# A change to a kernel

A Trainium2 kernel in Tile. Each change is traced through the code before it is run; then its result is given, and at the end why.

## The inputs

From the reference program:

~~~python
D_MODEL = 1024
BATCH = 1
SEQ = 256
DEPTH = 1
N_HEADS = 8
HEAD_DIM = 64
ATTN_WIDTH = N_HEADS * HEAD_DIM
MOBA_BLOCK = 256
MOBA_TOPK = 3
Q_CHUNK = 64
ROPE_THETA = 500000.0
ROT_DIM = HEAD_DIM // 4
CONV_GROUPS = 8
CONV_WIDTH = 512
CONV_K = 3
D_FF = 2816
FFN_CONV_K = 3
GATE_WIDTH = 2 * D_MODEL
IN_WIDTH = 3 * ATTN_WIDTH + 3 * CONV_WIDTH + GATE_WIDTH
DEEPNORM_ALPHA = (2.0 * DEPTH) ** 0.25
DEEPNORM_BETA = (8.0 * DEPTH) ** -0.25
LN_EPS = 1e-5
kernel_name = "hybrid_moba_shortconv_convffn_deepnorm"
_drawn_inputs = setup_inputs
def setup_inputs(seed: int = 0) -> dict:
    key = jax.random.key(seed)
    ks = jax.random.split(key, 16)
    f32 = jnp.float32
    nrm = lambda k, shape, s: jax.random.normal(k, shape, f32) * s
    return {
        "x": jax.random.normal(ks[0], (BATCH, SEQ, D_MODEL), f32),
        "positions": jnp.broadcast_to(jnp.arange(SEQ, dtype=jnp.int32), (BATCH, SEQ)),
        "w_in": nrm(ks[1], (DEPTH, D_MODEL, IN_WIDTH), D_MODEL ** -0.5),
        "b_gate": nrm(ks[2], (DEPTH, GATE_WIDTH), 0.1),
        "w_attn_out": nrm(ks[3], (DEPTH, ATTN_WIDTH, D_MODEL), ATTN_WIDTH ** -0.5),
        "conv_w_mix": nrm(ks[4], (DEPTH, CONV_K, CONV_WIDTH), CONV_K ** -0.5),
        "w_conv_out": nrm(ks[5], (DEPTH, CONV_WIDTH, D_MODEL), CONV_WIDTH ** -0.5),
        "w_o": nrm(ks[6], (DEPTH, D_MODEL, D_MODEL), DEEPNORM_BETA * D_MODEL ** -0.5),
        "ln1_g": 1.0 + nrm(ks[7], (DEPTH, D_MODEL), 0.02),
        "ln1_b": nrm(ks[8], (DEPTH, D_MODEL), 0.02),
        "w_up": nrm(ks[9], (DEPTH, D_MODEL, 2 * D_FF), D_MODEL ** -0.5),
        "conv_w_ffn": nrm(ks[10], (DEPTH, FFN_CONV_K, 2 * D_FF), FFN_CONV_K ** -0.5),
        "w_down": nrm(ks[11], (DEPTH, D_FF, D_MODEL), DEEPNORM_BETA * D_FF ** -0.5),
        "ln2_g": 1.0 + nrm(ks[12], (DEPTH, D_MODEL), 0.02),
        "ln2_b": nrm(ks[13], (DEPTH, D_MODEL), 0.02),
    }
def setup_inputs(seed=0):
    import zlib
    import numpy as np
    out = dict(_drawn_inputs(seed))
    spreads = {}
    factors = {'b_gate': 5.188, 'ln1_g': 2.749, 'ln1_b': 2.867, 'ln2_g': 2.891, 'ln2_b': 2.747}
    for name, (base, spread) in spreads.items():
        noise = np.random.default_rng([zlib.crc32(name.encode()), seed]).standard_normal(out[name].shape)
        drawn = base * np.exp(spread * noise) if base else spread * noise
        out[name] = __import__('jax').numpy.asarray(drawn.astype(out[name].dtype))
    for name, factor in factors.items():
        out[name] = (out[name] * factor).astype(out[name].dtype)
    return out
~~~

## The kernel

This version passes the check below. Parts that the changes do not touch are left out, as marked.

~~~python
import math
from contextlib import ExitStack
import concourse.bass as bass
import concourse.tile as tile
from concourse import mybir
from concourse._compat import with_exitstack
F32 = mybir.dt.float32
F32R = mybir.dt.float32r
BF16 = mybir.dt.bfloat16
I32 = mybir.dt.int32
U16 = mybir.dt.uint16
AF = mybir.ActivationFunctionType
ALU = mybir.AluOpType
P = 128
S = 256
D = 1024
KT = D // P
H = 8
HD = 64
AW = 512
CW = 512
DFF = 2816
NP = DFF // P
ALPHA = 2.0 ** 0.25
EPS = 1e-5
SCALE = 1.0 / math.sqrt(HD)
NEG = -1e30
INV_FREQ = [1.0, 0.1939227432012558, 0.03760603070259094, 0.007292664609849453,
            0.0014142135623842478, 0.00027424818836152554, 5.318295734468848e-05,
            1.0313385246263351e-05]
TWO_PI = 6.283185307179586
PI_LO = 3.1415925
MAGIC = 12582912.0
def two_pi_parts(n, bits):
    parts, rest = [], TWO_PI
    for _ in range(n):
        e = math.floor(math.log2(rest))
        q = 2.0 ** (e - bits + 1)
        c = math.floor(rest / q) * q
        parts.append(c)
        rest -= c
    parts.append(rest)
    return parts
CHUNK = 2048
PIECES = {0: (0, 512, 1280, 1792), 1: (0, 768, 1792)}
OFF_B, OFF_C, OFF_H, OFF_G = 3 * AW, 3 * AW + CW, 3 * AW + 2 * CW, 3 * AW + 3 * CW
TAIL = 8
LAST = 4
ROW_BLOCKS = 9
def plan():
    chunks, units, first = [], [], {}
    def chunk(*us):
        c, off = len(chunks), 0
        chunks.append([])
        for k, n, blocks in us:
            chunks[c].append(len(units))
            units.append((c, off, k, n, blocks))
            off += k * n
        assert off <= CHUNK
    def mark(name):
        first[name] = len(units)
    def cols(w, c0):
        chunk(*[(8, P, [(w, 0, 8, c0 + u * P, c0 + (u + 1) * P)]) for u in range(2)])
    def rows(w, k):
        chunk(*[(1, D, [(w, k + u, k + u + 1, 0, D)]) for u in range(2)])
    mark("qkv")
# ... lines 67 to 104 left out
def transfers(chunks, units):
    out, at = [], 0
    for c, us in enumerate(chunks):
        end = units[us[-1]][1] + units[us[-1]][2] * units[us[-1]][3]
        cuts = PIECES.get(c, (0, end))
        assert cuts[-1] == end
        out.append([])
        for a, b in zip(cuts, cuts[1:]):
            out[c].append((a, b, at))
            at += P * (b - a)
    return out
@with_exitstack
def layer_kernel(ctx: ExitStack, tc: tile.TileContext, x, wpack, cpack, ln1_g, ln1_b, ln2_g, ln2_b, out):
    nc = tc.nc
    cst = ctx.enter_context(tc.tile_pool(name="cst", bufs=1))
    big = ctx.enter_context(tc.tile_pool(name="big", bufs=1))
    wp = ctx.enter_context(tc.tile_pool(name="wp", bufs=1))
    tmp = ctx.enter_context(tc.tile_pool(name="tmp", bufs=1))
    psum = ctx.enter_context(tc.tile_pool(name="psum", bufs=4, space=bass.MemoryType.PSUM))
    single = ExitStack()
    ps_pool = single.enter_context(tc.tile_pool(name="qk", bufs=2, space=bass.MemoryType.PSUM))
    ctx.enter_context(tc.manual_schedule())
    def acc_bank(name):
        return psum.tile([P, 512], F32, tag="acc", name=name)
    def ps_bank(name):
        return ps_pool.tile([P, 512], F32, tag="ps", name=name)
    def scratch(shape, name, bufs=None, tag="scr"):
        return tmp.tile(shape, F32, tag=tag, name=name, bufs=bufs or 6)
    halves = None
    xr = None
    RAW_BUFS, HL_BUFS = 3, 9
    RAW_HOMES = {3: "d8", 4: "e8", 5: "rows", 6: "x"}
    EARLY = RAW_BUFS + len(RAW_HOMES)
    chunks, plan_units, U = plan()
    blocks = transfers(chunks, plan_units)
    units = [dict(chunk=c, off=off, shape=(k, n), h=None, l=None) for c, off, k, n, _ in plan_units]
    raws = []
    XR_CHUNK = 26
    def issue_dma(c):
        nonlocal xr
        while len(raws) <= c and len(raws) < len(chunks):
            i = len(raws)
            if i in RAW_HOMES:
                t = big.tile([P, CHUNK], F32, tag=RAW_HOMES[i], name=f"raw{i}")
            else:
                t = wp.tile([P, CHUNK], F32, tag="raw", name=f"raw{i}", bufs=RAW_BUFS)
            raws.append(t)
            for a, b, off in blocks[i]:
                nc.sync.dma_start(t[:, a:b], wpack[off:off + P * (b - a)].rearrange("(p n) -> p n", p=P))
            if i == XR_CHUNK:
                xr = big.tile([P, 2, D], F32, tag="x", name="xr")
                nc.sync.dma_start(xr, x[0].rearrange("(t p) d -> p t d", p=P))
    LAST_UNITS = [U[("dn", i // 2)] + i % 2 for i in range(NP - LAST, NP)]
    rowsum = cst.tile([P, LAST], F32, name="rowsum")
    unread = []
    def alloc(u, part, tag):
        k, n = units[u]["shape"]
        units[u][part] = wp.tile([P, k, n], F32R, tag=tag, name=f"{tag}{u}", bufs=HL_BUFS)
    def split_start(u):
        issue_dma(units[u]["chunk"] + RAW_BUFS - 1)
        alloc(u, "h", "wh")
        alloc(u, "l", "wl")
        return units[u]["h"], units[u]["l"]
    def split_h(u):
        issue_dma(units[u]["chunk"] + RAW_BUFS - 1)
        alloc(u, "h", "wh")
        nc.scalar.activation(units[u]["h"], raw_of(u), AF.Copy)
        if u in LAST_UNITS:
            j = LAST_UNITS.index(u)
            if j == 0:
                unread.append(big.tile([P, LAST, 512], F32, tag="x", name="unread"))
            nc.scalar.activation(unread[0][:, j], raw_of(u)[:, 0, 512:D], AF.Copy, accum_out=rowsum[:, j:j + 1])
    def split_l(u):
        alloc(u, "l", "wl")
        nc.vector.tensor_tensor(units[u]["l"], raw_of(u), units[u]["h"].bitcast(F32), op=ALU.subtract)
    def raw_of(u):
        un = units[u]
        k, n = un["shape"]
        return raws[un["chunk"]][:, un["off"]:un["off"] + k * n].rearrange("p (k n) -> p k n", k=k)
    def split_part(u, k0, k1, eng=None):
        un = units[u]
        hl_split(un["h"][:, k0:k1], un["l"][:, k0:k1], raw_of(u)[:, k0:k1], eng)
    def split(u, eng=None):
        if u < len(units) and units[u]["h"] is None:
            split_start(u)
            split_part(u, 0, units[u]["shape"][0], eng)
        elif u < len(units) and units[u]["l"] is None:
            split_l(u)
    def low(l, src, h):
        nc.vector.tensor_tensor(l, src, h.bitcast(F32), op=ALU.subtract)
    def hl_split(h, l, src, eng=None):
        nc.scalar.activation(h, src, AF.Copy)
        (eng or nc.vector).tensor_tensor(l, src, h.bitcast(F32), op=ALU.subtract)
    ident = cst.tile([P, P], F32, name="ident")
# ... lines 199 to 203 left out
    def warm_up(n):
        some = nc.const_aps.tensor(1.0, (P, P), BF16)
        for i in range(n):
            nc.tensor.matmul(warm[:, 0:P], some, some, start=True, stop=True)
    warm_up(31)
    mask = cst.tile([P, 384], F32, name="mask")
# ... lines 210 to 215 left out
    MASK = [mask[:, 0:128], mask[:, 128:384]]
    PCOL = [slice(0, 128), slice(128, 384)]
    neghalf = cst.tile([P, 1], F32, name="neghalf")
    nc.gpsimd.memset(neghalf, -0.5)
    neghalf2 = cst.tile([P, 1], F32, name="neghalf2")
    ones32 = cst.tile([P, 2], F32, name="ones32")
    nc.gpsimd.memset(ones32, 1.0)
    ones = cst.tile([P, 2], F32R, name="ones")
    invf = cst.tile([P, 8], F32, name="invf")
    for i, f in enumerate(INV_FREQ):
        nc.gpsimd.memset(invf[:, i:i + 1], f)
    consts = cst.tile([P, 162], F32, name="consts")
    nc.sync.dma_start(consts, cpack)
    posi = consts[:, 160:162].bitcast(I32)
    xT = big.tile([P, KT, 2, S], F32R, tag="xT", name="xT")
    xh, xl = xT[:, :, 0], xT[:, :, 1]
    def w_ffn(tap, j):
        return consts[:, tap * 44 + j:tap * 44 + j + 1]
    def bias_gate(j):
        return consts[:, 132 + j:133 + j]
    def w_mix(tap, j):
        return consts[:, 148 + tap * 4 + j:149 + tap * 4 + j]
    cs = cst.tile([P, 2, 2, 8], F32, name="cs")
    RT = {}
    def rope_tables(part):
# ... lines 241 to 251 left out
        posf = cst.tile([P, 2], F32, name="posf")
        nc.vector.tensor_copy(posf, posi)
        ang = cst.tile([P, 2, 8], F32, name="ang")
        nc.vector.tensor_tensor(ang, posf[:, :, None].to_broadcast([P, 2, 8]),
                                invf[:, None, :].to_broadcast([P, 2, 8]), op=ALU.mult)
        n = RT["n"] = cst.tile([P, 2, 2, 8], F32, name="nrev")
        r = RT["r"] = cst.tile([P, 2, 2, 8], F32, name="rrem")
# ... lines 259 to 263 left out
    def mm3(o, ah, al, bh, bl, start, stop):
        nc.tensor.matmul(o, ah, bh, start=start, stop=False)
        nc.tensor.matmul(o, ah, bl, start=False, stop=False)
        nc.tensor.matmul(o, al, bh, start=False, stop=stop)
    def unit_rows(u, k0, banks, ah, al, first, last, ts=(0, 1)):
        un = units[u]
        nk = un["shape"][0]
        for t in ts:
            for k in range(nk):
                mm3(banks[t], ah[:, k0 + k, t * P:(t + 1) * P], al[:, k0 + k, t * P:(t + 1) * P],
                    un["h"][:, k, :], un["l"][:, k, :], first and k == 0, last and k == nk - 1)
    def cols_wide(u, bank, b, n0=0):
        un = units[u]
        for k in range(un["h"].shape[1]):
            nc.tensor.matmul(bank, un["h"][:, k, n0:n0 + P], b[:, k].rearrange("p a s -> p (a s)"), start=k == 0, stop=False)
    def cols_narrow(u, bank, b, n0=0):
        un = units[u]
        nk = un["l"].shape[1]
        for k in range(nk):
            nc.tensor.matmul(bank[:, 0:S], un["l"][:, k, n0:n0 + P], b[:, k, 0], start=False, stop=k == nk - 1)
    def cols_pair(u, second, banks, b):
        cols_wide(u, banks[-1], b)
        if second:
            cols_narrow(u - 1, banks[0], b)
            cols_narrow(u, banks[1], b)
    LA = 4
    QK = [ps_pool.tile([P, 2, AW], F32, tag="qk", name=f"qk{t}") for t in range(2)]
    qkH = qkHT = None
    qkT = big.tile([P, 2, 2, KT, P], F32R, tag="b16", name="qkT")
    vpt = big.tile([P, 3584], F32R, tag="c16", name="vpt")
    vp = vpt[:, 0:2048].rearrange("p (t g n) -> p t g n", t=2, g=4)
    PT = vpt[:, 2048:3584].rearrange("p (a j n) -> p a j n", a=2, j=2)
    aT = yT = None
    def qk_plain(t, m):
        nonlocal qkH
        if qkH is None:
            qkH = big.tile([P, 2, 2, 2 * AW], U16, tag="rows", name="qkH")
        src = QK[t][:, m].bitcast(U16).rearrange("p (h d w) -> p w h d", d=HD, w=2)
        dst = qkH[:, t].rearrange("p w (m h d) -> p w m h d", m=2, d=HD)
        nc.scalar.activation(dst[:, :, m, :, 16:HD], src[:, :, :, 16:HD], AF.Copy)
    def rope(t):
        xv = QK[t].rearrange("p a (h d) -> p (a h) d", d=HD)[:, :, 0:16].rearrange("p h (i f) -> p h i f", i=2)
        a = scratch([P, 16, 2, 8], f"ra{t}")
        b = scratch([P, 16, 2, 8], f"rb{t}")
        co = cs[:, 0, t][:, None, None, :].to_broadcast([P, 16, 2, 8])
        si = cs[:, 1, t][:, None, None, :].to_broadcast([P, 16, 2, 8])
        nc.vector.tensor_tensor(a, xv, co, op=ALU.mult)
        nc.vector.tensor_tensor(b, xv, si, op=ALU.mult)
        nc.vector.tensor_tensor(a[:, :, 0, :], a[:, :, 0, :], b[:, :, 1, :], op=ALU.subtract)
        nc.vector.tensor_tensor(a[:, :, 1, :], a[:, :, 1, :], b[:, :, 0, :], op=ALU.add)
        dst = qkH[:, t].rearrange("p w (h d) -> p w h d", d=HD)[:, :, :, 0:16]
        nc.vector.tensor_copy(dst, a.rearrange("p h i f -> p (h i f)").bitcast(U16).rearrange("p (h d w) -> p w h d", d=16, w=2))
    def qk_transpose(t):
        nonlocal qkHT
        if qkHT is None:
            qkHT = big.tile([P, 2, 16, P], U16, tag="x", name="qkHT")
        nc.sync.dma_start_transpose(qkHT[:, t], qkH[:, t].rearrange("p w n -> p (w n)"))
    QW = {}
    def qk_words(e, t):
        w = QW[e, t] = scratch([P, 2, S], f"qw{e}{t}", tag="pr", bufs=2)
        src = qkHT[:, t].rearrange("p (w m g) q -> p w m (g q)", w=2, m=2)[:, :, :, e * 256:(e + 1) * 256]
        dst = w.rearrange("p m n -> p (m n)").bitcast(U16)
        if STEPS["qwE"][2 * e + t]:
            nc.vector.tensor_copy(dst.rearrange("p (m n w) -> p w m n", m=2, w=2), src)
        else:
            nc.scalar.activation(dst.rearrange("p (m n w) -> p m n w", m=2, w=2), src.rearrange("p w m n -> p m n w"), AF.Copy)
    def qk_part(a, e, t):
        return qkT[:, a, t].rearrange("p (m g) q -> p m (g q)", m=2)[:, :, e * 256:(e + 1) * 256]
    def qk_h(e, t):
        nc.scalar.activation(qk_part(0, e, t), QW[e, t], AF.Copy)
    def qk_l(e, t):
        low(qk_part(1, e, t), QW[e, t], qk_part(0, e, t))
    SB, SM, PR = {}, {}, {}
# ... lines 337 to 349 left out
    def masked(p):
        st = tmp.tile([P, 16], F32, tag="st", name=f"st{p}", bufs=4)
        if p == 2:
            SM["late"] = big.tile([P, 2, 2, 384], F32, tag="rows", name="sm23")
# ... lines 354 to 362 left out
    def exps(p):
        sm, st = SM[p]
        for t in range(2):
            for j in range(2):
                i = 2 * t + j
                nc.scalar.activation(sm[:, j, PCOL[t]], sm[:, j, PCOL[t]], AF.Exp, bias=st[:, 4 + i:5 + i],
                                     accum_out=st[:, 8 + i:9 + i])
        PR[p] = (sm, st)
    def normalize(p):
        pr, st = PR[p]
        nc.vector.reciprocal(st[:, 12:16], st[:, 8:12])
        for t in range(2):
            for j in range(2):
                i = 2 * t + j
                nc.vector.tensor_scalar(pr[:, j, PCOL[t]], pr[:, j, PCOL[t]], st[:, 12 + i:13 + i], None, op0=ALU.mult)
    def words(p):
        return PR[p][0].rearrange("p j n -> p (j n)").bitcast(U16).rearrange("p (n h) -> p h n", h=2)
    def probs_halves(p):
        nonlocal halves
        if p == 0:
            halves = big.tile([P, 2, 1536], U16, tag="x", name="halves")
        nc.vector.tensor_copy(halves[:, 0].rearrange("p (h n) -> p h n", h=2), words(p))
    def probs_T(p):
        nc.sync.dma_start_transpose(halves[:, 1].rearrange("p (m q) -> p m q", q=P), halves[:, 0])
    def probs_words(p):
        src = halves[:, 1].rearrange("p (h n) -> p h n", h=2)
        if STEPS["wE"][p]:
            nc.vector.tensor_copy(words(p), src)
        else:
            nc.scalar.activation(words(p).rearrange("p h n -> p n h"), src.rearrange("p h n -> p n h"), AF.Copy)
    def probs_h(p):
        nc.scalar.activation(PT[:, 0], PR[p][0], AF.Copy)
    def probs_l(p):
        low(PT[:, 1], PR[p][0], PT[:, 0])
    def attend(p):
        o = PR[p, "o"] = ps_bank(f"av{p}").rearrange("p (j s) -> p j s", j=2)
        for j in range(2):
            js = slice(j * P, (j + 1) * P)
            for a in range(2):
                nc.tensor.matmul(o[:, j], vp[:, 0, p, js], PT[:, a, j, 0:256], start=a == 0, stop=False)
            for a in range(2):
                nc.tensor.matmul(o[:, j, P:S], vp[:, 1, p, js], PT[:, a, j, 256:384], start=False, stop=a == 1)
    def attend_out(p):
        c = PR[p, "c"] = scratch([P, 2, S], f"ac{p}")
        nc.scalar.activation(c[0:HD], PR[p, "o"][HD:P], AF.Copy)
    def attend_sum(p):
        c, o = PR[p, "c"], PR[p, "o"]
        nc.vector.tensor_tensor(c[HD:P, 0], o[0:HD, 1], c[0:HD, 1], op=ALU.add)
        nc.vector.tensor_tensor(c[0:HD, 0], o[0:HD, 0], c[0:HD, 0], op=ALU.add)
    def attend_h(p):
        nonlocal aT
        if aT is None:
            aT = big.tile([P, 4, 2, S], F32R, tag="d8", name="aT")
        nc.scalar.activation(aT[:, p, 0, :], PR[p, "c"][:, 0], AF.Copy)
    def attend_l(p):
        low(aT[:, p, 1, :], PR[p, "c"][:, 0], aT[:, p, 0, :])
    beside = {}
    def at(u, part, f, *a):
        beside.setdefault(u, {}).setdefault(part, []).append((f, a))
    def at_once(u, part, f, *a):
        beside.setdefault(u, {}).setdefault(part, []).insert(0, (f, a))
    done = {"h": 0, "l": 0}
    SPLIT_LAST = U[("up", 0)]
    def slot(u, products=None):
        if products:
            products()
        mine = beside.pop(u, {})
        for f, a in mine.get("pe", []) + mine.get("act", []):
            f(*a)
        ahead = AHEAD[u - C0] if 0 <= u - C0 < len(AHEAD) else (LA + 1, LA)
        while done["h"] <= min(u + ahead[0], SPLIT_LAST):
            if units[done["h"]]["h"] is None:
                split_h(done["h"])
            done["h"] += 1
        for f, a in mine.get("act2", []) + mine.get("first", []):
            f(*a)
        while done["l"] <= min(u + ahead[1], SPLIT_LAST):
            if units[done["l"]]["l"] is None:
                split_l(done["l"])
            done["l"] += 1
        for f, a in mine.get("dve", []):
            f(*a)
    def v_parts(t):
        o = vp[:, t].rearrange("p g (a d) -> p g a d", d=HD)
        return o[:, :, 0:4:2], o[:, :, 1:4:2], banks[2][t].rearrange("p (g j d) -> p g j d", g=4, j=2)
    def evac_v():
        for t in range(2):
            h, _, b = v_parts(t)
            nc.scalar.activation(h, b, AF.Copy)
    def v_low(t):
        h, l, b = v_parts(t)
        low(l, b, h)
    def open_ps():
        nonlocal ps_pool
        single.close()
        ps_pool = single.enter_context(tc.tile_pool(name="ps", bufs=4, space=bass.MemoryType.PSUM))
    C0 = U[OFF_H]
    STEPS = dict(vl=[3, 0],
# ... lines 461 to 495 left out
    AHEAD = list(zip(STEPS["lah"], STEPS["lal"]))
    def on(engine, step, f, *a):
        u, part = divmod(step, 2)
        at(C0 + u, (("act", "act2"), ("first", "dve"))[engine][part], f, *a)
    for t in range(2):
        at(C0, "first", rope, t)
        at(C0, "first", qk_transpose, t)
    for t in range(2):
        on(1, STEPS["vl"][t], v_low, t)
    at(C0 + 2, "first", open_ps)
    for i in range(4):
        on(STEPS["qwE"][i], STEPS["qw"][i], qk_words, i // 2, i % 2)
# ... lines 508 to 525 left out
    def x_split(k):
        issue_dma(max(k + RAW_BUFS - 1, min(k, RAW_BUFS) + EARLY - 1))
        if k == 1:
            nc.vector.tensor_copy(xh[:, k, :], raws[k][:, 0:S])
            low(xl[:, k, :], raws[k][:, 0:S], xh[:, k, :])
        else:
            hl_split(xh[:, k, :], xl[:, k, :], raws[k][:, 0:S])
    def qkv_split(k):
        if k < KT:
            x_split(k)
            u = U["qkv"] + 3 * k + 1
            if k < 3:
                split_start(u)
                split_part(u, 0, 1)
                split_part(u, 1, 2)
            split(u)
            split(u + 1)
    def qkv_weights(k, m):
        ua, ub = (units[U["qkv"] + 3 * k + 1 + e] for e in range(2))
        return (ub["h"][:, 0, :], ub["l"][:, 0, :]) if m == 2 else (ua["h"][:, m, :], ua["l"][:, m, :])
    banks = [[QK[t][:, m] for t in range(2)] for m in range(2)] + [[acc_bank(f"v{t}") for t in range(2)]]
    def qkv_passes(k, m, ts, ps):
        wh, wl = qkv_weights(k, m)
        for t in ts:
            for p in ps:
                nc.tensor.matmul(banks[m][t], (xl if p == 2 else xh)[:, k, t * P:(t + 1) * P], wl if p == 1 else wh,
                                 start=k == 0 and p == 0, stop=k == KT - 1 and p == 2)
    def low_last(k, m):
        for p in (0, 2, 1):
            qkv_passes(k, m, (0, 1), (p,))
    w0, wh0, wl0 = (a[:, 0] for a in (raw_of(1), *split_start(1)))
    def first_q(c, ps):
        cc = slice(c * 256, c * 256 + 256)
        for p in ps:
            for t in range(2):
                nc.tensor.matmul(banks[0][t][:, cc], (xl if p == 2 else xh)[:, 0, t * P:(t + 1) * P],
                                 (wl0 if p == 1 else wh0)[:, cc], start=c == 0 and p == 0, stop=False)
    issue_dma(EARLY - 1)
    nc.scalar.activation(xh[:, 0, :], raws[0][:, 0:S], AF.Copy)
    nc.vector.tensor_copy(wh0[:, 0:256], w0[:, 0:256])
    nc.vector.tensor_tensor(xl[:, 0, :], raws[0][:, 0:S], xh[:, 0, :].bitcast(F32), op=ALU.subtract)
    first_q(0, (0, 2))
    low(wl0[:, 0:256], w0[:, 0:256], wh0[:, 0:256])
    first_q(0, (1,))
    hl_split(wh0[:, 256:512], wl0[:, 256:512], w0[:, 256:512])
    first_q(1, (0, 2, 1))
    split_part(1, 1, 2)
    low_last(0, 1)
    w2, h2, l2 = (a[:, 0] for a in (raw_of(2), *split_start(2)))
    nc.scalar.activation(h2[:, 0:256], w2[:, 0:256], AF.Copy)
    nc.vector.tensor_copy(h2[:, 256:512], w2[:, 256:512])
    low(l2, w2, h2)
# ... lines 578 to 580 left out
    for k in range(1, KT):
        for m in range(3):
            if KT - 3 <= k < KT - 1 and m < 2:
                split(C0 + 2 * (k - KT + 3) + m)
            if k == 1:
# ... lines 586 to 588 left out
            elif m < 2:
# ... lines 590 to 592 left out
                qkv_passes(k, 2, (m,), (0, 1, 2))
            else:
                evac_v()
        qkv_split(k + 2)
        if 2 <= k <= 4:
            rope_tables(k - 2)
    done["h"] = done["l"] = C0 + 4
    CB = {}
    z16 = big.tile([P, 4096], U16, tag="e8", name="z16")
    b16 = big.tile([P, 4096], U16, tag="d8", name="b16")
    def planes(a):
        return a.rearrange("p (w n) -> p w n", w=2)
    def h_copy(t):
        CB["z", t] = scratch([P, 512], f"cz{t}")
        nc.scalar.activation(CB["z", t], CB["h"][t], AF.Copy)
    def z_mul(t):
        nc.vector.tensor_tensor(CB["z", t], CB["c"][t], CB["z", t], op=ALU.mult)
    def z_halves(t):
        dst, src = planes(z16[:, t * 1024:(t + 1) * 1024]), CB["z", t].bitcast(U16).rearrange("p (n w) -> p w n", w=2)
        if STEPS["zhE"][t]:
            nc.vector.tensor_copy(dst, src)
        else:
            nc.scalar.activation(dst, src, AF.Copy)
    def turn(t, a):
        nc.sync.dma_start_transpose(a[:, 2048:].rearrange("p (m t q) -> p m t q", t=2, q=P)[:, :, t], a[:, t * 1024:(t + 1) * 1024])
    def turned(a, pr):
        return planes(a[:, 2048:])[:, :, pr * 512:(pr + 1) * 512].rearrange("p w (e s) -> p w e s", e=2)
    def join(eng, dst, src):
        if eng:
            nc.vector.tensor_copy(dst, src)
        else:
            nc.scalar.activation(dst.rearrange("p w e s -> p e s w"), src.rearrange("p w e s -> p e s w"), AF.Copy)
    def conv1(pr):
        z = CB["z", "T", pr] = scratch([P, 2, S + 2], f"z{pr}", tag="z", bufs=1)
        nc.vector.memset(z[:, :, 0:2], 0.0)
        dst = z.rearrange("p e s -> p (e s)").bitcast(U16).rearrange("p (e s w) -> p w e s", e=2, w=2)[:, :, :, 2:S + 2]
        join(STEPS["c1E"][pr], dst, turned(z16, pr))
    def b_halves(t):
        nc.scalar.activation(planes(b16[:, t * 1024:(t + 1) * 1024]), CB["b"][t].bitcast(U16).rearrange("p (n w) -> p w n", w=2), AF.Copy)
        turn(t, b16)
    def b_words(pr):
        CB["b", pr] = scratch([P, 2, S], f"cb{pr}")
        dst = CB["b", pr].rearrange("p e s -> p (e s)").bitcast(U16).rearrange("p (e s w) -> p w e s", e=2, w=2)
        join(STEPS["bjE"][pr], dst, turned(b16, pr))
    def conv2_act(pr, e):
        if e == 0:
            CB["t", pr] = scratch([P, 2, S], f"ct{pr}")
        nc.scalar.activation(CB["t", pr][:, e], CB["z", "T", pr][:, e, 2:S + 2], AF.Copy, scale=w_mix(2, 2 * pr + e))
    def conv2_dve(pr, e):
        z, t = CB["z", "T", pr], CB["t", pr]
        for tap in (1, 0):
            nc.vector.scalar_tensor_tensor(t[:, e], z[:, e, tap:S + tap], w_mix(tap, 2 * pr + e), t[:, e],
                                           op0=ALU.mult, op1=ALU.add)
    def conv3(pr):
        t = CB["t", pr]
        nc.vector.tensor_tensor(t, CB["b", pr], t, op=ALU.mult)
    def conv4_act(pr):
        nonlocal yT
        if yT is None:
            yT = big.tile([P, 4, 2, S], F32R, tag="e8", name="yT")
        nc.scalar.activation(yT[:, 2 * pr:2 * pr + 2, 0, :], CB["t", pr], AF.Copy)
    def conv4_dve(pr):
        low(yT[:, 2 * pr:2 * pr + 2, 1, :], CB["t", pr], yT[:, 2 * pr:2 * pr + 2, 0, :])
# ... lines 656 to 670 left out
    GB = {}
    gates = None
    def gate_sum_act(j):
        g = GB["s", j] = scratch([P, S], f"gs{j}", tag="gs", bufs=3)
        nc.scalar.activation(g, GB[j][:, S:2 * S], AF.Copy)
    def gate_part(j):
        return gates[:, j % 8, j // 8, :]
    def gate_sum_dve(j):
        nonlocal gates
        if gates is None:
            gates = big.tile([P, 8, 2, S], F32, tag="b16", name="gates")
        nc.vector.tensor_tensor(gate_part(j), GB.pop(j)[:, 0:S], GB.pop(("s", j)), op=ALU.add)
    def gate(j):
        nc.scalar.activation(gate_part(j), gate_part(j), AF.Sigmoid, bias=bias_gate(j))
# ... lines 685 to 688 left out
    for j in range(16):
        on(0, STEPS["sg"][j], gate, j)
    def two_units(u, names, home=acc_bank):
        banks = []
        for e in range(2):
            banks.append(home(names[e]))
            slot(u + e, lambda: cols_pair(u + e, e == 1, banks, xT))
        return banks
    for nm, off in (("h", OFF_H), ("c", OFF_C), ("b", OFF_B)):
        CB[nm] = [acc_bank(f"{nm}{t}") for t in range(2)]
        for v in range(4):
            slot(U[off] + v, lambda: unit_rows(U[off] + v, 2 * v, CB[nm], xh, xl, v == 0, v == 3))
    for j in range(0, 16, 2):
        GB[j], GB[j + 1] = two_units(U[("g", 0)] + j, [f"g{j + e}" for e in range(2)], ps_bank if j in STEPS["ps"] else acc_bank)
    mT = big.tile([P, 2, KT, S], F32R, tag="c16", name="mT")
    single.close()
    pairs = ctx.enter_context(tc.tile_pool(name="pairs", bufs=2, space=bass.MemoryType.PSUM))
    def ps_pair(name):
        return pairs.tile([P, 2, 512], F32, tag="pair", name=name)
    M = {}
    def mix_act(i):
        t = M["t", i] = scratch([P, 2, S], f"m{i}")
        nc.scalar.activation(t, M[i][:, :, S:2 * S], AF.Copy)
    def mix_sum(i):
        t = M["t", i]
        nc.vector.tensor_tensor(t, M.pop(i)[:, :, 0:S], t, op=ALU.add)
    def mix_dve(i):
        t = M["t", i]
        nc.vector.tensor_tensor(t, gates[:, i], t, op=ALU.mult)
        nc.gpsimd.tensor_tensor(t[:, 0], t[:, 0], t[:, 1], op=ALU.add)
    def mix_h(i):
        nc.scalar.activation(mT[:, 0, i, :], M["t", i][:, 0], AF.Copy)
    def mix_l(i):
        low(mT[:, 1, i, :], M.pop(("t", i))[:, 0], mT[:, 0, i, :])
    Y0 = U[("ao", 0)]
    def mixed(i):
        M[i] = ps_pair(f"y{i}")
        half, e, n0 = i // 4, i // 2 % 2, i % 2 * P
        parts = [(U[("co", half)] + e, M[i][:, 1], yT, n0), (U[("ao", half)] + e, M[i][:, 0], aT, n0)]
        if i == 0:
            for part in parts:
                cols_wide(*part)
                cols_narrow(*part)
        else:
            for f in (cols_wide, cols_narrow):
                for part in parts:
                    f(*part)
    for i in range(8):
        at(Y0 + i + 1, "act", mix_act, i)
        at(Y0 + i + 1, "first" if i else "dve", mix_sum, i)
        at(Y0 + i + 1, "dve", mix_dve, i)
    for i in range(8):
# ... lines 741 to 744 left out
    ln1 = big.tile([P, 2, D], F32, tag="d8", name="ln1")
    for i, g in enumerate((ln1_g, ln1_b)):
        nc.gpsimd.dma_start(ln1[:, i, :], bass.AP(tensor=g.tensor, offset=g.offset, ap=[[0, P], [1, D]]))
    def norm_stats(r, stats, pieces):
        mv = tmp.tile([P, 4], F32, tag="mv", name="mv", bufs=4)
        nc.vector.bn_aggr(mv[:, 0:2], stats[:, 0:pieces, :])
        nc.gpsimd.tensor_tensor(mv[:, 3:4], mv[:, 1:2], neghalf, op=ALU.pow)
        return mv
    def norm_apply(o, r, mv, g, b):
        nc.vector.scalar_tensor_tensor(o, r, mv[:, 0:1], g, op0=ALU.subtract, op1=ALU.mult)
        nc.vector.scalar_tensor_tensor(o, o, mv[:, 3:4], b, op0=ALU.mult, op1=ALU.add)
    x1 = big.tile([P, 2, D], F32, tag="rows", name="x1")
    x1T = big.tile([P, KT, 2, S], F32R, tag="xT", name="x1T")
    def with_eps(stats):
        nc.vector.tensor_scalar(stats[:, 0, 2:3], stats[:, 0, 2:3], EPS * D, None, op0=ALU.add)
    def residual(t, nh, bank, res, r, stats, piece, c0, c1):
        nc.vector.scalar_tensor_tensor(r[:, c0:c1], res[:, t, c0:c1], ALPHA, bank[:, c0 - nh * 512:c1 - nh * 512],
                                       op0=ALU.mult, op1=ALU.add)
        nc.vector.bn_stats(stats[:, piece, :], r[:, c0:c1])
        if piece == 0:
            with_eps(stats)
    def norm1(t, r, stats):
        mv = norm_stats(r, stats, 2)
        for c in range(2):
            cc = slice(c * 512, (c + 1) * 512)
            norm_apply(x1[:, t, cc], r[:, cc], mv, ln1[:, 0, cc], ln1[:, 1, cc])
    def wo_rows(k, t, banks, nhs=(0, 1)):
        un = units[U["wo"] + k]
        for nh in nhs:
            mm3(banks[nh], mT[:, 0, k, t * P:(t + 1) * P], mT[:, 1, k, t * P:(t + 1) * P],
                un["h"][:, 0, nh * 512:(nh + 1) * 512], un["l"][:, 0, nh * 512:(nh + 1) * 512], k == 0, k == 7)
    r1 = [xr[:, t] for t in range(2)]
    st1 = [tmp.tile([P, 4, 6], F32, tag="stats", name=f"stats{t}", bufs=2) for t in range(2)]
    banks = [acc_bank(f"o0{nh}") for nh in range(2)]
    for k in range(8):
        slot(U["wo"] + k, lambda: wo_rows(k, 0, banks))
    for nh in range(2):
        residual(0, nh, banks[nh], xr, r1[0], st1[0], nh, nh * 512, nh * 512 + 512)
    norm1(0, r1[0], st1[0])
    nc.scalar.activation(neghalf2, neghalf, AF.Silu)
    nc.scalar.activation(ones, ones32, AF.Copy)
    banks = [acc_bank(f"o1{nh}") for nh in range(2)]
    for k in range(4):
        wo_rows(k, 1, banks)
        if k < 3:
            split(U[("up", 0)] + 1 + k)
    for k in range(4, 8):
        wo_rows(k, 1, banks, (0,))
    def x1_transpose(t, cs=(0, 1)):
        for c in cs:
            b = acc_bank(f"x1t{t}{c}")
            for j in range(4):
                nc.tensor.transpose(b[:, j * P:(j + 1) * P], x1[:, t, (4 * c + j) * P:(4 * c + j + 1) * P], ident)
            hl_split(x1T[:, 4 * c:4 * c + 4, 0, t * P:(t + 1) * P], x1T[:, 4 * c:4 * c + 4, 1, t * P:(t + 1) * P],
                     b.rearrange("p (j t) -> p j t", j=4))
    ln2 = big.tile([P, 2, D], F32, tag="e8", name="ln2")
    for i, g in enumerate((ln2_g, ln2_b)):
        nc.gpsimd.dma_start(ln2[:, i, :], bass.AP(tensor=g.tensor, offset=g.offset, ap=[[0, P], [1, D]]))
    FT = {}
    PB = {}
    def f_tile(i):
        g = i // 8
        if g not in FT:
            FT[g] = big.tile([P, 8, 2, S], F32R, tag=("b16", "c16", "b16")[g], name=f"f{g}")
        return FT[g][:, i % 8]
    def ffn0_act(i):
        PB["b", i] = scratch([P, 2, S], f"fb{i}")
        nc.scalar.activation(PB["b", i], PB[i][:, :, S:2 * S], AF.Copy)
    def ffn0_dve(i):
        both = PB.pop(("b", i))
        nc.vector.tensor_tensor(both, PB[i][:, :, 0:S], both, op=ALU.add)
        PB[i] = both.rearrange("p a t -> p (a t)")
    def ffn1_act(i):
        PB["c", i] = [scratch([P, S], f"fc{i}_{a}", tag="fc", bufs=4) for a in range(2)]
        for a, j in ((0, i), (1, NP + i)):
            nc.scalar.activation(PB["c", i][a], PB[i][:, a * S:(a + 1) * S], AF.Copy, scale=w_ffn(2, j))
    def ffn1_dve(i):
        pb = PB[i]
        for a, j in ((0, i), (1, NP + i)):
            c = PB["c", i][a]
            nc.vector.scalar_tensor_tensor(c[:, 1:S], pb[:, a * S:a * S + S - 1], w_ffn(1, j), c[:, 1:S],
                                           op0=ALU.mult, op1=ALU.add)
            nc.vector.scalar_tensor_tensor(c[:, 2:S], pb[:, a * S:a * S + S - 2], w_ffn(0, j), c[:, 2:S],
                                           op0=ALU.mult, op1=ALU.add)
    def ffn2_act(i):
        PB["s", i] = scratch([P, S], f"fs{i}")
        nc.scalar.activation(PB["s", i], PB["c", i][0], AF.Silu)
    def ffn2_dve(i):
        PB["f", i] = scratch([P, S], f"ff{i}")
        nc.vector.tensor_tensor(PB["f", i], PB.pop(("s", i)), PB.pop(("c", i))[1], op=ALU.mult)
    def ffn3_act(i):
        nc.scalar.activation(f_tile(i)[:, 0, :], PB["f", i], AF.Copy)
    def ffn3_dve(i):
        ft = f_tile(i)
        nc.vector.tensor_tensor(ft[:, 1, :], PB.pop(("f", i)), ft[:, 0, :].bitcast(F32), op=ALU.subtract)
    UT = {}
    def rows_halves(c, t):
        if c not in UT:
            UT[c] = big.tile([P, 4096], U16, tag="d8", name=f"up16_{c}")
        half = UT[c][:, t * 1024:(t + 1) * 1024]
        nc.scalar.activation(half.rearrange("p (w n) -> p w n", w=2),
                             PB["rows", c][t].bitcast(U16).rearrange("p (n w) -> p w n", w=2), AF.Copy)
        turned = UT[c][:, 2048:4096].rearrange("p (m t q) -> p m t q", t=2, q=P)
        nc.sync.dma_start_transpose(turned[:, :, t], half)
    def rows_words(c, i, eng):
        PB[2 * c + i] = scratch([P, 512], f"pb{2 * c + i}")
        src = UT[c][:, 2048:4096].rearrange("p (w i n) -> p i w n", w=2, i=2)[:, i]
        if eng:
            nc.vector.tensor_copy(PB[2 * c + i].bitcast(U16).rearrange("p (n w) -> p w n", w=2), src)
        else:
            nc.scalar.activation(PB[2 * c + i].bitcast(U16).rearrange("p (n w) -> p n w", w=2), src.rearrange("p w n -> p n w"),
                                 AF.Copy)
    def nothing(*_):
        pass
    def words_act(i):
        if JOIN[i] == 0:
            rows_words(i // 2, i % 2, 0)
    def words_dve(i):
        if JOIN[i] == 1:
            rows_words(i // 2, i % 2, 1)
    def rows_act(c):
        for t in range(2):
            rows_halves(c, t)
    JOIN = {i: 1 for i in range(2 * ROW_BLOCKS)}
    FFN = ((ffn0_act, ffn0_dve), (ffn1_act, ffn1_dve), (ffn2_act, ffn2_dve), (ffn3_act, ffn3_dve),
           (rows_act, nothing), (words_act, words_dve))
    residual(1, 0, banks[0], xr, r1[1], st1[1], 0, 0, 512)
    x1_transpose(0)
    for k in range(4, 8):
        wo_rows(k, 1, banks, (1,))
    residual(1, 1, banks[1], xr, r1[1], st1[1], 1, 512, 1024)
    norm1(1, r1[1], st1[1])
    u0 = U[("up", 0)]
    def block_rows(c, v, t, bank):
        unit_rows(U[("up", c)] + v, 2 * v, {t: bank}, x1T[:, :, 0], x1T[:, :, 1], v == 0, v == 3, ts=(t,))
    def up0_rows(t):
        bank = acc_bank("up0_1") if t else ps_pair("up0_0")[:, 0]
        for v in range(4):
            if t == 0 and v == 3:
                x1_transpose(1, (0,))
            block_rows(0, v, t, bank)
        return bank
    issue_dma(units[u0 + 4]["chunk"] + RAW_BUFS - 1)
    PB["rows", 0] = [up0_rows(0)]
    x1_transpose(1, (1,))
    rows_halves(0, 0)
    for v in range(4, 8):
        split(u0 + v)
    PB["rows", 0].append(up0_rows(1))
    rows_halves(0, 1)
    dacc = [[acc_bank(f"d{t}{nh}") for nh in range(2)] for t in range(2)]
    def down(i, ts=(0, 1), nhs=(0, 1)):
        un = units[U[("dn", i // 2)] + i % 2]
        ft = f_tile(i)
        for t in ts:
            for nh in nhs:
                mm3(dacc[t][nh], ft[:, 0, t * P:(t + 1) * P], ft[:, 1, t * P:(t + 1) * P],
                    un["h"][:, 0, nh * 512:(nh + 1) * 512], un["l"][:, 0, nh * 512:(nh + 1) * 512],
                    i == 0, i == (NP - 1 if t == 0 else NP - LAST - 1 if nh else NP - TAIL - 1))
    def down_on(i, bank, c0, c1):
        un = units[U[("dn", i // 2)] + i % 2]
        ft = f_tile(i)
        for a, w in ((0, "h"), (0, "l"), (1, "h")):
            nc.tensor.matmul(bank, ft[:, a, P:2 * P], un[w][:, 0, c0:c1], start=False, stop=a == 1 and i == NP - 1,
                             skip_group_check=True)
    seq = []
    for c in range(1, NP // 2):
        down_units = [("d", d, U[("dn", d // 2)] + d % 2) for d in (2 * c - 4, 2 * c - 3) if 0 <= d < NP - TAIL]
        if c < ROW_BLOCKS:
            seq.extend([("u", (c, v), U[("up", c)] + v) for v in range(4)])
            seq.extend(down_units)
        else:
            for e in range(2):
                seq.extend([("g", 2 * c + e, U[("up", c)] + e), ("v", 2 * c + e, U[("up", c)] + 2 + e)])
                seq.extend(down_units[e:e + 1])
    tail_from = len(seq)
    for d in range(NP - TAIL, NP):
        seq.append(("t", d, U[("dn", d // 2)] + d % 2))
    steps = {}
    def step(k, *stages):
        steps.setdefault(k, []).extend(stages)
    def tile_steps(k, i):
        for st in (1, 2, 3):
            step(k + st, (st, i))
    for k, (kind, i, u) in enumerate(seq):
        if kind == "u" and i[1] == 3:
            step(k, (4, i[0]))
            for e in range(2):
                step(k + 3 + e, (5, 2 * i[0] + e))
                tile_steps(k + 3 + e, 2 * i[0] + e)
        elif kind == "v":
            step(k, (0, i))
            tile_steps(k, i)
    for i in range(2):
        step(1 + i, (5, i))
        tile_steps(1 + i, i)
    done = {"h": u0 + 8 - seq[0][2], "l": u0 + 8 - seq[0][2]}
    def slot(k, stages):
        for st, i in stages:
            FFN[st][0](i)
        la = LA if k < 20 else LA + 1
        while done["h"] < min(len(seq), k + la + 2):
            split_h(seq[done["h"]][2])
            done["h"] += 1
        while done["l"] < min(len(seq), k + la + 1):
            split_l(seq[done["l"]][2])
            done["l"] += 1
        for st, i in stages:
            FFN[st][1](i)
    for k, (kind, i, u) in enumerate(seq[:tail_from]):
        if kind == "u":
            c, v = i
            if v == 0:
                pair = ps_pair(f"u{c}")
                PB["rows", c] = [pair[:, t] for t in range(2)]
            for t in range(2):
                block_rows(c, v, t, pair[:, t])
        elif kind == "g":
            pair, first_unit = ps_pair(f"pb{i}"), u
            cols_wide(u, pair[:, 0], x1T)
        elif kind == "v":
            cols_wide(u, pair[:, 1], x1T)
            cols_narrow(first_unit, pair[:, 0], x1T)
            cols_narrow(u, pair[:, 1], x1T)
            PB[i] = pair
        else:
            down(i)
        slot(k, steps.pop(k, []))
    late = {NP - 4: (0,), NP - 3: (0,), NP - 2: (0,), NP - 1: ()}
    for k in range(TAIL):
        i = NP - TAIL + k
        if k < TAIL - LAST:
            down(i, (0,))
            down(i, (1,), (1,))
        else:
            down(i, (0,), late[i])
        slot(tail_from + k, steps.pop(tail_from + k, []))
    for i, nh in ((NP - 4, 1), (NP - 3, 1), (NP - 1, 0), (NP - 2, 1), (NP - 1, 1)):
        down(i, (0,), (nh,))
    assert not steps
    sums = tmp.tile([P, 8], F32, tag="sums", name="sums", bufs=1)
    def seed(c, o, bank, cc):
        nc.vector.scalar_tensor_tensor(o, x1[:, 1, cc], ALPHA, bank, op0=ALU.mult, op1=ALU.add,
                                       accum_out=sums[:, c:c + 1] if c else None)
    cols3 = (slice(0, 512), slice(512, 768), slice(768, D))
    seed(0, dacc[1][0], dacc[1][0], cols3[0])
    pairs = [ps_pair(f"e{c}") for c in range(2)]
    tail_banks = (dacc[1][0], *(pair[:, 0, 0:256] for pair in pairs))
    fs = big.tile([P, LAST, 2, P], F32, tag="d8", name="fs")
    for j in range(LAST):
        nc.scalar.activation(fs[:, j], f_tile(NP - LAST + j)[:, :, P:2 * P].bitcast(F32), AF.Copy, scale=rowsum[:, j:j + 1])
    def fs_add(a, b):
        nc.gpsimd.tensor_tensor(a, a, b, op=ALU.add)
# ... lines 998 to 1001 left out
    fsr = big.tile([P, 2, P], F32R, tag="xT", name="fsr")
    for c in (1, 2):
        seed(c, tail_banks[c], dacc[1][1][:, 256 * c - 256:256 * c], cols3[c])
    r0 = x1[:, 0]
    stats = tmp.tile([P, 4, 6], F32, tag="stats", name="rstats", bufs=2)
    for nh in range(2):
        residual(0, nh, dacc[0][nh], x1, r0, stats, nh, nh * 512, nh * 512 + 512)
    mv = norm_stats(r0, stats, 2)
    hl_split(fsr[:, 0], fsr[:, 1], fs[:, 0, 0])
    nc.vector.tensor_tensor(sums[:, 3:4], sums[:, 1:2], sums[:, 2:3], op=ALU.add)
    for c in range(2):
        cc = slice(c * 512, (c + 1) * 512)
        norm_apply(r0[:, cc], r0[:, cc], mv, ln2[:, 0, cc], ln2[:, 1, cc])
        for a in range(0, P, P // 2):
            nc.sync.dma_start(out[0, a:a + P // 2, cc], r0[a:a + P // 2, cc])
    mean = acc_bank("mean")
    for i in range(NP - TAIL, NP):
        down_on(i, tail_banks[0], 0, 512)
        if i == NP - 2:
            for part_hl in range(2):
                nc.tensor.matmul(mean[:, 0:2], fsr[:, part_hl], ones, start=part_hl == 0, stop=part_hl == 1)
    for c in (1, 2):
        for i in range(NP - LAST, NP):
            down_on(i, tail_banks[c], cols3[c].start, cols3[c].stop)
    nc.vector.tensor_scalar(sums[:, 5:6], mean[:, 0:1], sums[:, 3:4], -1.0 / D, op0=ALU.add, op1=ALU.mult)
    res = wp.tile([P, CHUNK], F32, tag="raw", name="res", bufs=RAW_BUFS)
    stats = tmp.tile([P, 4, 6], F32, tag="stats", name="rstats1", bufs=2)
    mv = tmp.tile([P, 4], F32, tag="mv", name="mv", bufs=4)
    def scaled(c):
        nc.vector.scalar_tensor_tensor(res[:, cols3[c]], tail_banks[c], sums[:, 4:5], ln2[:, 0, cols3[c]],
                                       op0=ALU.add, op1=ALU.mult)
    for piece, bank in enumerate((tail_banks[0][:, 0:256], tail_banks[0][:, 256:512], *tail_banks[1:])):
        nc.vector.bn_stats(stats[:, piece, :], bank)
        if piece == 1:
            nc.vector.bn_aggr(mv[:, 0:2], stats[:, 0:2, :])
            nc.vector.tensor_scalar(sums[:, 4:5], mv[:, 0:1], -512.0 / D, sums[:, 5:6], op0=ALU.mult, op1=ALU.add)
            with_eps(stats)
        if piece in (1, 2):
            scaled(piece - 1)
    nc.vector.bn_aggr(mv[:, 0:2], stats)
    nc.gpsimd.tensor_tensor(mv[:, 3:4], mv[:, 1:2], neghalf, op=ALU.pow)
    scaled(2)
    for cc in (slice(0, 256), slice(256, 640), slice(640, D)):
        nc.vector.scalar_tensor_tensor(res[:, cc], res[:, cc], mv[:, 3:4], ln2[:, 1, cc], op0=ALU.mult, op1=ALU.add)
        nc.sync.dma_start(out[0, P:2 * P, cc], res[:, cc])
_INS = ['x', 'ln1_g', 'ln1_b', 'ln2_g', 'ln2_b']
def packed(inputs):
# ... lines 1049 to 1052 left out
    chunks, units, _ = plan()
    rows = np.zeros((len(chunks), P, CHUNK), np.float32)
    for c, off, k, n, blocks in units:
        for w, k0, k1, c0, c1 in blocks:
            m = (k1 - k0) * (c1 - c0)
            rows[c, :, off:off + m] = mats[w][k0 * P:k1 * P, c0:c1].reshape(k1 - k0, P, c1 - c0).transpose(1, 0, 2).reshape(P, m)
            off += m
    wpack = np.concatenate([rows[c, :, a:b].ravel() for c, cuts in enumerate(transfers(chunks, units)) for a, b, _ in cuts])
    cpack = np.concatenate([f["conv_w_ffn"][0].reshape(3, 2 * NP, P).transpose(2, 0, 1).reshape(P, 6 * NP),
                            f["b_gate"][0].reshape(16, P).T,
                            f["conv_w_mix"][0].reshape(3, 4, P).transpose(2, 0, 1).reshape(P, 12),
                            f["positions"][0].astype(np.int32).reshape(2, P).T.copy().view(np.float32)], axis=1)
    return dict(wpack=wpack, cpack=np.ascontiguousarray(cpack))
def kernel(**inputs):
    import numpy as np
# ... lines 1068 to 1071 left out
    for name, a in {**{n: np.ascontiguousarray(inputs[n]) for n in _INS}, **packed(inputs)}.items():
        arrays[f"in_{name}"] = a
        aps[name] = nc.dram_tensor(f"in_{name}", a.shape, mybir.dt.from_np(a.dtype), kind="ExternalInput").ap()
    o = nc.dram_tensor("out_0", (1, S, D), F32, kind="ExternalOutput").ap()
    with tile.TileContext(nc) as tc:
        layer_kernel(tc, *(aps[n] for n in ("x", "wpack", "cpack", "ln1_g", "ln1_b", "ln2_g", "ln2_b")), o)
    r = run_bass_kernel_spmd(nc, [arrays], core_ids=[0])
    return r.results[0]["out_0"]
~~~

## The check

Each version is built for the chip and then run in the instruction-level simulator with its race detector on. The run must end, and the outputs must be finite and agree with the reference within bounds. A version can fail by a data race, a semaphore race, a deadlock, NaN or inf, wrong values, a read of memory that it has not written, or a refusal by the build. The simulator fills memory that was never written with NaN and refuses most reads of bytes that still belong to an earlier tile. Tile gives a tile its slot at its first write; tiles of one tag take their slots in the order in which the code first writes them, while other ready work may be reordered; a deadlock over slots is found when the kernel is built.

## Change 1, to the kernel above

~~~diff
--- before.py
+++ after.py
@@ -840,7 +840,7 @@
     UT = {}
     def rows_halves(c, t):
         if c not in UT:
-            UT[c] = big.tile([P, 4096], U16, tag="d8", name=f"up16_{c}")
+            UT[c] = big.tile([P, 4096], U16, tag="d8" if c % 2 else "x", name=f"up16_{c}")
         half = UT[c][:, t * 1024:(t + 1) * 1024]
         nc.scalar.activation(half.rearrange("p (w n) -> p w n", w=2),
                              PB["rows", c][t].bitcast(U16).rearrange("p (n w) -> p w n", w=2), AF.Copy)
@@ -873,25 +873,61 @@
     for k in range(4, 8):
         wo_rows(k, 1, banks, (1,))
     residual(1, 1, banks[1], xr, r1[1], st1[1], 1, 512, 1024)
-    norm1(1, r1[1], st1[1])
     u0 = U[("up", 0)]
+    def high(u):
+        alloc(u, "h", "wh")
+        nc.scalar.activation(units[u]["h"], raw_of(u), AF.Copy)
+    issue_dma(units[u0 + 4]["chunk"] + RAW_BUFS - 1)
+    for v in range(4, 7):
+        high(u0 + v)
+    x1w = big.tile([P, 3, D], F32, tag="c16", name="x1w")
+    x1H, x1HT = (x1w[:, i].bitcast(U16).rearrange("p (c n) -> p c n", c=2) for i in range(2))
+    mv = norm_stats(r1[1], st1[1], 2)
+    for c in range(2):
+        cc = slice(c * 512, (c + 1) * 512)
+        norm_apply(x1[:, 1, cc], r1[1][:, cc], mv, ln1[:, 0, cc], ln1[:, 1, cc])
+        nc.scalar.activation(x1H[:, c].rearrange("p (w n) -> p w n", w=2),
+                             x1[:, 1, cc].bitcast(U16).rearrange("p (n w) -> p w n", w=2), AF.Copy)
+        nc.sync.dma_start_transpose(x1HT[:, c].rearrange("p (m q) -> p m q", q=P), x1H[:, c])
+    high(u0 + 7)
+    for v in range(4, 8):
+        split_l(u0 + v)
+    def x1_words(c):
+        w32 = x1w[:, 2, c * 512:(c + 1) * 512]
+        if (1, 1)[c]:
+            nc.scalar.activation(w32.bitcast(U16).rearrange("p (n w) -> p n w", w=2),
+                                 x1HT[:, c].rearrange("p (w n) -> p n w", w=2), AF.Copy)
+        else:
+            nc.vector.tensor_copy(w32.bitcast(U16).rearrange("p (n w) -> p w n", w=2),
+                                  x1HT[:, c].rearrange("p (w n) -> p w n", w=2))
+        hl_split(x1T[:, 4 * c:4 * c + 4, 0, P:2 * P], x1T[:, 4 * c:4 * c + 4, 1, P:2 * P],
+                 w32.rearrange("p (j t) -> p j t", j=4))
     def block_rows(c, v, t, bank):
         unit_rows(U[("up", c)] + v, 2 * v, {t: bank}, x1T[:, :, 0], x1T[:, :, 1], v == 0, v == 3, ts=(t,))
-    def up0_rows(t):
-        bank = acc_bank("up0_1") if t else ps_pair("up0_0")[:, 0]
+    first = [ps_pair(f"u{c}") for c in range(2)]
+    for c in range(2):
+        PB["rows", c] = [first[c][:, t] for t in range(2)]
+    for v in range(4):
+        block_rows(0, v, 0, first[0][:, 0])
+    rows_halves(0, 0)
+    for part in ("h", "l"):
         for v in range(4):
-            if t == 0 and v == 3:
-                x1_transpose(1, (0,))
-            block_rows(0, v, t, bank)
-        return bank
-    issue_dma(units[u0 + 4]["chunk"] + RAW_BUFS - 1)
-    PB["rows", 0] = [up0_rows(0)]
-    x1_transpose(1, (1,))
-    rows_halves(0, 0)
-    for v in range(4, 8):
+            un = units[u0 + 4 + v]
+            for k in range(2):
+                for row in (0, 1) if part == "h" else (0,):
+                    nc.tensor.matmul(first[1][:, 0], x1T[:, 2 * v + k, row, 0:P], un[part][:, k, :],
+                                     start=part == "h" and v == k == row == 0, stop=part == "l" and v == 3 and k == 1)
+    for c in range(2):
+        x1_words(c)
+    rows_halves(1, 0)
+    for v in range(4):
+        block_rows(0, v, 1, first[0][:, 1])
+    for v in range(8, 12):
         split(u0 + v)
-    PB["rows", 0].append(up0_rows(1))
     rows_halves(0, 1)
+    for v in range(4):
+        block_rows(1, v, 1, first[1][:, 1])
+    rows_halves(1, 1)
     dacc = [[acc_bank(f"d{t}{nh}") for nh in range(2)] for t in range(2)]
     def down(i, ts=(0, 1), nhs=(0, 1)):
         un = units[U[("dn", i // 2)] + i % 2]
@@ -908,7 +944,7 @@
             nc.tensor.matmul(bank, ft[:, a, P:2 * P], un[w][:, 0, c0:c1], start=False, stop=a == 1 and i == NP - 1,
                              skip_group_check=True)
     seq = []
-    for c in range(1, NP // 2):
+    for c in range(2, NP // 2):
         down_units = [("d", d, U[("dn", d // 2)] + d % 2) for d in (2 * c - 4, 2 * c - 3) if 0 <= d < NP - TAIL]
         if c < ROW_BLOCKS:
             seq.extend([("u", (c, v), U[("up", c)] + v) for v in range(4)])
@@ -935,10 +971,10 @@
         elif kind == "v":
             step(k, (0, i))
             tile_steps(k, i)
-    for i in range(2):
-        step(1 + i, (5, i))
-        tile_steps(1 + i, i)
-    done = {"h": u0 + 8 - seq[0][2], "l": u0 + 8 - seq[0][2]}
+    for i in range(4):
+        step(i, (5, i))
+        tile_steps(i, i)
+    done = {"h": u0 + 12 - seq[0][2], "l": u0 + 12 - seq[0][2]}
     def slot(k, stages):
         for st, i in stages:
             FFN[st][0](i)
~~~

### Trace

1. Hunks in order.
 - `rows_halves`: `UT[c]` takes tag `"d8"` for odd c and `"x"` for even c. It is still 8192 B per partition.
 - Middle block: `norm1(1, ...)` is inlined. Row block 1 of x1 is now transposed by DMA through `x1w` (tag `"c16"`, 12288 B) instead of by PE. Up blocks 0 and 1 are both computed here, into two `ps_pair` tiles. Units u0+4..7 are split in two passes (`high`, `split_l`), and u0+8..11 are split later.
 - `seq` starts at c=2.
 - The steps of tiles 0..3 begin at slots 0..3, and `done` starts from u0+12.

2. Tag `"x"`: is any tile displaced while still read? The printed order is raw6, qkHT, halves, xr, UT[0], UT[2], ..., UT[8], unread. `xr` is read last through `r1[1]` in `norm_apply`, which comes before `rows_halves(0, 0)`. UT[0] is read by `rows_words` in slots 0 and 1, and UT[2] is written in slot 3. The far end needs the length of `seq`. c=2..8 give 6 entries each (0..41), c=9 and 10 give 4 each (42..49), and `tail_from` is 50. UT[8] is written in slot 39 and read in slots 42 and 43. `unread` is written when unit 18 (index 54) is split: `k + la + 2` with la=5 exceeds 54 first at k=48. That is after slot 43, and 8192 B fits. Closed.

3. Tag `"d8"`, from ln1 on: ln1, UT[1], UT[3], UT[5], UT[7], fs. ln1 is read last in the inlined `norm_apply`, before `rows_halves(1, 0)`. UT[1] is read in slots 2 and 3, and UT[3] is written in slot 9. UT[7] is written at 33 and read at 36 and 37; fs comes after the tail. Closed.

4. Tag `"c16"`: vpt, mT, x1w, f1. mT is read last by `wo_rows(k, 1, banks, (1,))`, issued before x1w's first write. x1w is read last by the `low` inside `x1_words(1)`. f1 starts at `ffn3_act(8)`, far inside the slots. x1w's 12288 B is below mT's 16384 B. Closed.

5. Do the x1w layouts return the right words? `x1w[:, i].bitcast(U16)` is [P, 2048], seen as c=2 by n=1024. `x1H[:, c]` holds plane w, then column n of 512. The transpose gives `x1HT[p, m, q] = x1H[q, 128m + p]`, with m = 4w + j. Read as `(w n)`, n = 128j + q. The ACT copy interleaves w back into `w32`, so word 128j+q of partition p is x1[q, 512c + 128j + p]. The destination `x1T[:, 4c + j, ., P + q]` wants exactly that. All of row 2 of x1w that is read is written first. A u16 value passes through fp32 exactly. Closed.

6. Transposes: the Trainium skill warns that two transposing streams in flight corrupt each other. These, like those of `rows_halves`, are all issued from `nc.sync`, so there is one stream. They are 2-byte, into SBUF, with 128 partitions and offsets in multiples of 2048 B. The ACT writer and the later ACT reader are ordered with the DMA by Tile's tracked accesses to the tile.

7. Weight slots, 9 each for `wh` and `wl`. Order: wo0..7, u0..u0+3, u0+4, ... Then u0+4 takes wo3's slot, and u0+5, 6, 7 take those of wo4, 5, 6. Their PE readers are issued earlier, in the `(1,)` loop. u0+8 takes wo7's; u0+9, 10, 11 take those of u0, u0+1, u0+2, which `block_rows(0, v, 1, ...)` reads just before the split. `wl` follows the same order. Slot 0 splits index 4 (over u0+3) and index 5 (over u0+4, read by `block_rows(1, 0, 1, ...)`). In general index k+5 displaces k-4, and from k=20 on k+6 displaces k-3. Closed.

8. Raw data for `high`, which issues no DMA itself: `issue_dma(units[u0 + 4]["chunk"] + 2)` stands before it, and u0+4..7 fill that chunk and the next at two units per chunk. `plan` is partly left out, but the original `done` expression fits up1 at u0+4. `split(u0 + 8)` then asks for two chunks further, over slots whose readers (`high`, `split_l`) are already queued on ACT and DVE and need nothing from that DMA. No cycle.

9. PSUM: `first` uses both `pairs` buffers, four banks, after y6 and y7. Each t has its own bank. For `first[1][:, 0]`, `v == k == row == 0` in part "h" starts once. Part "h" adds xh·wh and xl·wh, part "l" adds xh·wl, and the stop is on v=3, k=1. These are the three products of `mm3`, over all eight k. x1T columns 0:P come from `x1_transpose(0)`. No other group opens in that bank. With the other x1t and up0_1 banks gone, acc runs o00, o01, o10, o11, x1t00, x1t01, d00..d11; d00 takes o10's bank after `residual(1, 0, ...)`, and d01 takes x1t00's after its split. u2 displaces u0, read by `rows_halves(0, 0)` and `(0, 1)`; u3 displaces u1 likewise.

10. Engine orders, for a cycle. ACT: high ×3, x1H copies, high(u0+7), UT[0] half 0, x1_words, UT[1] half 0, splits, and so on. PE: up0 t0, up1 t0, up0 t1, up1 t1. DVE: norm, split_l ×4, the lows of x1_words, splits. UT[0] half 0 needs up0 t0 and the last read of xr in `norm_apply`; x1_words needs transposes fed by earlier ACT copies; PE's t1 rows need x1_words; the splits of u0+9..11 need up0 t1, which precedes them in the code and needs no later split. No cycle.

11. Slots: `done` is u0+12 - (u0+8) = 4, index 4 being d0, the first unit not split. Tile 0 runs words in slot 0 and stages 1, 2, 3 in slots 1, 2, 3; `down(0)` is at k=4. Tile 1 ends in slot 4 and `down(1)` is at k=5. Tile 3 ends in slot 6 and `down(3)` is at 11. These reads are tight but later. All steps are popped: the last is 49+3 = 52, below 57.

12. Four tiles in consecutive slots: does `scr` with 6 buffers hold? Order: pb0, pb1, fs0, ff0, pb2, fs1, ff1, pb3, fs2, ff2, fs3, ff3. ff1 (slot 3) displaces pb0, read last in slot 1. pb3 displaces fs0, read last in slot 2. ff2 (slot 4) displaces ff0, read last in slot 3. fs3 (slot 5) displaces fs1, read last in slot 3. `fc` with 4: tile 2's pair (slot 3) displaces tile 0's, read last in slot 2. Closed.

13. Weighing: no step leaves a fault. The riskiest new accesses are `unread` taking tag `"x"` behind UT[8], closed by slot 48 against 43, and `down(1)` at k=5, closed by `tile_steps(i, i)` ending in slot 4. The forecast is a pass, with the left-out lines of `plan` as the remainder of doubt.

Verdict before the run: it passes the check (chance of passing: 88 in 100).

### Result

The version passed the check.

## Why change 1 passed

A near version deadlocked:

~~~text
DeadlockException: Deadlock detected!
Tile up16_2_2072 (needed by I-2073, InstActivation from kernel.py::845) is waiting for a slot of tag 'd8' of pool 'big' (bufs=1); all of that tag's slots are held by up16_1_1882.
If the tiles on a line above must be live at the same time, raise bufs= for their tag or give some of them another tag.
  line 1112, in kernel: with tile.TileContext(nc) as tc:
~~~

From that version to this one:

~~~diff
--- before.py
+++ after.py
@@ -841,5 +841,5 @@
     def rows_halves(c, t):
         if c not in UT:
-            UT[c] = big.tile([P, 4096], U16, tag="d8" if c else "x", name=f"up16_{c}")
+            UT[c] = big.tile([P, 4096], U16, tag="d8" if c % 2 else "x", name=f"up16_{c}")
         half = UT[c][:, t * 1024:(t + 1) * 1024]
         nc.scalar.activation(half.rearrange("p (w n) -> p w n", w=2),
@@ -975,5 +975,5 @@
         step(i, (5, i))
         tile_steps(i, i)
-    done = {"h": u0 + 8 - seq[0][2], "l": u0 + 8 - seq[0][2]}
+    done = {"h": u0 + 12 - seq[0][2], "l": u0 + 12 - seq[0][2]}
     def slot(k, stages):
         for st, i in stages:
~~~

`UT` tiles live in pool `big`, bufs=1, so a new tile of a tag waits until the old one is fully read. With `seq` starting at c=2, `rows_act(2)` runs in slot 3. `step(i, (5, i))` puts the last read of UT[1], `rows_words(1, 1, 1)`, in the same slot, and `slot` calls every `FFN[st][0]` before any `FFN[st][1]`. UT[2] is therefore first written ahead of that read. `tag="d8" if c % 2 else "x"` keeps them apart: UT[2] follows UT[0], read in slots 0 and 1, and UT[3] (slot 9) follows UT[1].

The near version's `"d8" if c else "x"` puts UT[1] and UT[2] on one slot; its message names up16_2 waiting for 'd8' held by up16_1. The likely cycle: on ACT, `ffn3_act(0)` stands behind `rows_halves(2, 0)`; on DVE, `ffn3_dve(0)` needs that copy and stands before `rows_words(1, 1, 1)`, which must end before the slot is free. The message gives the tiles, not this chain. Later row blocks are 6 slots apart and read 3 and 4 slots after writing, so the opening alone collides.

The slot rule comes from the message; the order comes from the code.

On a chip. No chip run of this version is shown, and a pass in the simulator leaves that open.

The trace in hindsight. The forecast was right. Steps 2 and 3 decided it: "UT[2] is written in slot 3" against UT[0]'s reads in slots 0 and 1, and UT[1] read in 2 and 3 with UT[3] at 9. The recount agrees, as do `tail_from` 50, slot 48 for `unread`, and the `scr` order.

Step 7 is partly false: "Their PE readers are issued earlier, in the `(1,)` loop" holds for wo4, 5, 6, but wo3 is last read in `for k in range(4)`; its slot is still free in time.

Step 8 rested on `plan`, partly left out; the pass settles that doubt for the build and simulator. Step 13 ranked `unread` and `down(1)` as riskiest, while the near failure lay at UT[1] and UT[2], already closed in steps 2 and 3.

To carry over. When a change moves a pipeline's opening iterations closer together, recount for each bufs=1 tag the slot of the next tile's first write against the old tile's last read, and within one slot the order of the ACT and DVE stages.
